# A change to a kernel

A Trainium2 kernel in Tile. Each change is traced through the code before it is run; then its result is given, and at the end why.

## The inputs

From the reference program:

~~~python
D_MODEL = 1024
BATCH = 1
SEQ = 512
DEPTH = 1
DEC_BATCH = 8
DEC_SEQ = 4
PAST_LEN = 4096
PAGE_SIZE = 128
N_META = 16
D_MIX = D_MODEL
D_MLSTM = D_MIX // 2
D_LRU = D_MIX - D_MLSTM
MLSTM_HEADS = 4
MLSTM_HEAD_DIM = D_MLSTM // MLSTM_HEADS
LRU_BLOCKS = 8
LRU_BLOCK_DIM = D_LRU // LRU_BLOCKS
CONV_WIDTH = 4
LRU_C = 8.0
CHUNK = 64
D_FF = ((8 * D_MODEL // 3 + 127) // 128) * 128
EPS = 1e-6
SPLITS = [D_MLSTM, 2 * D_MLSTM, 3 * D_MLSTM, 4 * D_MLSTM, 4 * D_MLSTM + MLSTM_HEADS,
          4 * D_MLSTM + 2 * MLSTM_HEADS, 4 * D_MLSTM + 2 * MLSTM_HEADS + D_LRU]
D_IN = 4 * D_MLSTM + 2 * MLSTM_HEADS + 2 * D_LRU
kernel_name = "hymba_mlstm_rglru_macaron_step"
~~~

The reference program's inputs, by name, type and shape:

~~~text
x_prompt: float32 [1, 512, 1024]
x_sample: float32 [8, 4, 1024]
state_mlstm_C: float32 [1, 8, 4, 128, 128]
state_mlstm_n: float32 [1, 8, 4, 128]
state_mlstm_m: float32 [1, 8, 4]
state_lru_h: float32 [1, 8, 512]
state_conv: float32 [1, 8, 3, 512]
meta_tokens: float32 [16, 1024]
g_ff1: float32 [1, 1024]
w_ff1_gate: float32 [1, 1024, 2816]
w_ff1_up: float32 [1, 1024, 2816]
w_ff1_down: float32 [1, 2816, 1024]
g_mix: float32 [1, 1024]
w_in: float32 [1, 1024, 3080]
b_gates: float32 [1, 8]
conv_w: float32 [1, 4, 512]
conv_b: float32 [1, 512]
w_rg_a: float32 [1, 8, 64, 64]
b_rg_a: float32 [1, 512]
w_rg_x: float32 [1, 8, 64, 64]
b_rg_x: float32 [1, 512]
lru_lambda: float32 [1, 512]
g_mlstm_out: float32 [1, 512]
g_lru_out: float32 [1, 512]
w_out: float32 [1, 1024, 1024]
g_ff2: float32 [1, 1024]
w_ff2_gate: float32 [1, 1024, 2816]
w_ff2_up: float32 [1, 1024, 2816]
w_ff2_down: float32 [1, 2816, 1024]
g_final: float32 [1024]
~~~

## The kernel

This version passes the check below.

~~~python
from contextlib import ExitStack
import concourse.bass as bass
import concourse.tile as tile
from concourse import mybir
from concourse._compat import with_exitstack
F32 = mybir.dt.float32
F32R = mybir.dt.float32r
AF = mybir.ActivationFunctionType
ALU = mybir.AluOpType
PSUM = bass.MemoryType.PSUM
P = 128
KD = 8
KF = 22
T = 560
C16 = 16
TQ = T - C16
NP = 528
NB = 8
H = 4
EPS = 1e-6
NEG = -1e30
G1, GM, G2, GF = 0, 8, 16, 24
CW = 32
CB = 48
BA = 52
BX = 56
LAM = 60
GH = 64
GL = 68
CS = 72
H0 = 168
N0 = 200
NCONST = 232
WO = (0, 512, 912, 1184, 1328, 1344)
WTOT = 1376
T0 = (16, 128, 256, 384, 512)
KROWS = (128, 128, 128, 128, 16, 32)
O_HP, O_HS, O_CP, O_CS, O_NP, O_NS = 0, 4, 36, 48, 144, 148
NOUT = 180
@with_exitstack
def hymba_step(ctx, tc, xT, wgu1, wdn1, win, wout, wgu2, wdn2, consts, small, c0t, wrg,
               y, o_small, o_m, o_cp, o_cs):
    nc = tc.nc
    act, dve, pool, pe = nc.scalar, nc.vector, nc.gpsimd, nc.tensor
    cst = ctx.enter_context(tc.tile_pool(name="cst", bufs=1))
    xsp = ctx.enter_context(tc.tile_pool(name="xsp", bufs=1))
    wp = ctx.enter_context(tc.tile_pool(name="wp", bufs=3))
    tp = ctx.enter_context(tc.tile_pool(name="tp", bufs=5))
    psm = ctx.enter_context(tc.tile_pool(name="psm", bufs=3, space=PSUM))
    psa = ctx.enter_context(tc.tile_pool(name="psa", bufs=2, space=PSUM))
    chunks = []
    def ff_chunks(wgu, wdn):
        for f in range(KF):
            chunks.append((wgu[f, 0], 1024))
            chunks.append((wgu[f, 1], 1024))
        for d in range(KD):
            for c, n in ((0, 1024), (1024, 1024), (2048, 768)):
                chunks.append((wdn[d, :, c:c + n], n))
    ff_chunks(wgu1, wdn1)
    for i in range(25):
        chunks.append((win[i], 1024))
    for d in range(KD):
        chunks.append((wout[d], 1024))
    ff_chunks(wgu2, wdn2)
    ready = {}
    state = {"emit": 0, "use": 0}
    AHEAD = 2
    def w_tiles(i):
        raw = wp.tile([P, 1024], F32, tag="raw", name="raw")
        hi = wp.tile([P, 1024], F32R, tag="hi", name="whi")
        lo = wp.tile([P, 1024], F32R, tag="lo", name="wlo")
        ready[i] = (hi, lo)
        return raw, hi, lo
    def w_part(i, t, c, n):
        raw, hi, lo = t
        nc.sync.dma_start(raw[:, c:c + n], chunks[i][0][:, c:c + n])
        act.copy(hi[:, c:c + n], raw[:, c:c + n])
        dve.tensor_tensor(lo[:, c:c + n], raw[:, c:c + n], hi[:, c:c + n], op=ALU.subtract)
    def prep_to(i):
        while state["emit"] <= min(i, len(chunks) - 1):
            j = state["emit"]
            w_part(j, w_tiles(j), 0, chunks[j][1])
            state["emit"] += 1
    def next_w():
        i = state["use"]
        state["use"] += 1
        prep_to(i + AHEAD)
        return ready.pop(i)
    def split_mm(ps, w, ks, xh, xl, c0, first, last, hfs=(0, 1), wk=None):
        wh, wl = w
        n = (T - c0) // 2
        for j, k in enumerate(ks):
            kk = k if wk is None else wk[j]
            ws = slice(kk * P, (kk + 1) * P)
            for i, (a, b) in enumerate(((wh, xh), (wh, xl), (wl, xh))):
                for hf in hfs:
                    pe.matmul(ps[:, hf, :n], a[:, ws], b[k][:, c0 + hf * n:c0 + hf * n + n],
                              start=first and j == 0 and i == 0,
                              stop=last and j == len(ks) - 1 and i == 2)
    def mm_tile(name="ps"):
        return psm.tile([P, 2, 512], F32, tag="mm", name=name)
    def aux_tile(name="aux"):
        return psa.tile([P, 512], F32, tag="aux", name=name)
    def halves(ap, n):
        return ap.rearrange("p (a b) -> p a b", a=2, b=n)
    X = cst.tile([P, KD, T], F32, name="X")
    C = cst.tile([P, NCONST], F32, name="C")
    sm = cst.tile([H, 10], F32, name="sm")
    eps_c = cst.tile([P, 1], F32, name="eps_c")
    pool.memset(eps_c, EPS)
    one_m = {}
    for n in (1024, 512, 128, 1):
        one_m[n] = cst.tile([P, P], F32, name=f"ones{n}")
        pool.memset(one_m[n], 1.0 / n)
    osm = cst.tile([P, NOUT], F32, name="osm")
    om = cst.tile([H, 9], F32, name="om")
    dum = cst.tile([P, 1], F32, name="dum")
    def new_xs():
        hi = [xsp.tile([P, T], F32R, tag=f"xh{k}", name=f"xh{k}") for k in range(KD)]
        lo = [xsp.tile([P, T], F32R, tag=f"xl{k}", name=f"xl{k}") for k in range(KD)]
        return hi, lo
    def newton(r, v, t, c=0.0):
        dve.scalar_tensor_tensor(t, v, c, r, op0=ALU.add, op1=ALU.mult)
        dve.scalar_tensor_tensor(t, t, -0.5, r, op0=ALU.mult, op1=ALU.mult)
        dve.scalar_tensor_tensor(r, t, 1.5, r, op0=ALU.add, op1=ALU.mult)
    def rsqrt(r, v, t):
        act.activation(r, v, AF.Abs_reciprocal_sqrt, bias=eps_c)
        newton(r, v, t, EPS)
    def tmp(name="tmp"):
        return tp.tile([P, T], F32, tag="t", name=name)
    class Norm:
        def __init__(self, gcol, c0):
            self.g, self.c0 = gcol, c0
            self.acc = cst.tile([P, T], F32, tag="acc", name="acc")
            self.r = cst.tile([P, T], F32, tag="r", name="r")
            self.hi = self.lo = None
        def split(self, d):
            c0 = self.c0
            if d == 0:
                self.hi, self.lo = new_xs()
            x = X[:, d, c0:]
            g = C[:, self.g + d:self.g + d + 1]
            act.activation(self.hi[d][:, c0:], x, AF.Identity, scale=g)
            dve.scalar_tensor_tensor(self.lo[d][:, c0:], x, g, self.hi[d][:, c0:].bitcast(F32),
                                     op0=ALU.mult, op1=ALU.subtract)
        def square(self, d):
            c0 = self.c0
            x = X[:, d, c0:]
            if d == 0:
                act.activation(self.acc[:, c0:], x, AF.Square)
            else:
                s = tmp("sq")
                act.activation(s[:, c0:], x, AF.Square)
                pool.tensor_tensor(self.acc[:, c0:], self.acc[:, c0:], s[:, c0:], op=ALU.add)
        def add(self, d):
            self.split(d)
            self.square(d)
        def finish(self):
            c0 = self.c0
            n = (T - c0) // 2
            t = tmp("rn")
            for hf in range(2):
                o = slice(c0 + hf * n, c0 + hf * n + n)
                ps = aux_tile("psn")
                pe.matmul(ps[:, :n], one_m[1024], self.acc[:, o], start=True, stop=True)
                rsqrt(self.r[:, o], ps[:, :n], t[:, o])
            return self.r
    def ffn_up(nrm, c0, hh, hl, f, pg, pu, r):
        n = (T - c0) // 2
        t, u = tmp("t"), tmp("u")
        tv, uv, rv = t[:, c0:], u[:, c0:], r[:, c0:]
        dve.tensor_tensor(halves(tv, n), pg[:, :, :n], halves(rv, n), op=ALU.mult)
        act.activation(tv, tv, AF.Silu)
        dve.tensor_tensor(halves(uv, n), pu[:, :, :n], halves(rv, n), op=ALU.mult)
        dve.tensor_tensor(uv, uv, tv, op=ALU.mult)
        act.copy(hh[f][:, c0:], uv)
        dve.tensor_tensor(hl[f][:, c0:], uv, hh[f][:, c0:], op=ALU.subtract)
    CK = [(0, 8), (8, 16), (16, 22)]
    def down_mm(ps, w3, hh, hl, c0, hfs=(0, 1), ck=CK):
        for c, (a, b) in enumerate(ck):
            w = next_w() if w3 is None else w3[c]
            split_mm(ps, w, range(a, b), hh, hl, c0, a == 0, b == KF, hfs, range(b - a))
    def h_tiles(hp):
        return ([hp.tile([P, T], F32R, name=f"hh{f}") for f in range(KF)],
                [hp.tile([P, T], F32R, name=f"hl{f}") for f in range(KF)])
    def resid(ps, d, c0, hfs=(0, 1)):
        n = (T - c0) // 2
        xv = halves(X[:, d, c0:], n)[:, hfs[0]:hfs[-1] + 1]
        dve.scalar_tensor_tensor(xv, ps[:, hfs[0]:hfs[-1] + 1, :n], 0.5, xv, op0=ALU.mult, op1=ALU.add)
    n1 = Norm(G1, 0)
    nc.sync.dma_start(C, consts)
    nc.sync.dma_start(X[:, 0, :], xT[0])
    act.activation(dum, eps_c, AF.Identity)
    wt = [w_tiles(i) for i in range(3)]
    state["emit"] = 3
    with tc.tile_pool(name="hp1", bufs=1) as hp:
        hh, hl = h_tiles(hp)
        p3 = [mm_tile("pg"), mm_tile("pu"), mm_tile("pg")]
        have_x, have_w, done = -1, [0, 0, 0], [0, 0, 0]
        for kind, j in (("w", 0), ("x", 0), ("x", 1), ("w", 1), ("x", 2), ("w", 2), ("x", 3), ("w", 0), ("x", 4),
                        ("w", 1), ("x", 5), ("w", 2), ("x", 6), ("x", 7)):
            if kind == "w":
                w_part(j, wt[j], have_w[j] * P, 512)
                have_w[j] += 4
            else:
                if j:
                    nc.sync.dma_start(X[:, j, :], xT[j])
                n1.split(j)
                n1.square(j)
                have_x = j
            if (kind, j) == ("x", 7):
                r = n1.finish()
            for i in range(3):
                ks = range(done[i], min(have_x + 1, have_w[i]))
                if ks:
                    split_mm(p3[i], ready[i], ks, n1.hi, n1.lo, 0, ks[0] == 0, ks[-1] == KD - 1)
                    done[i] = ks[-1] + 1
        nc.sync.dma_start(sm, small)
        for i in range(3):
            next_w()
        for f in range(KF):
            pg, pu = (p3[0], p3[1]) if f == 0 else (p3[2] if f == 1 else mm_tile("pg"), mm_tile("pu"))
            if f > 1:
                split_mm(pg, next_w(), range(KD), n1.hi, n1.lo, 0, True, True)
            if f > 0:
                split_mm(pu, next_w(), range(KD), n1.hi, n1.lo, 0, True, True)
            ffn_up(n1, 0, hh, hl, f, pg, pu, r)
        nm = Norm(GM, 0)
        for d in range(KD):
            ps = mm_tile("pd")
            down_mm(ps, None, hh, hl, 0)
            resid(ps, d, 0)
            nm.add(d)
    n2 = Norm(G2, C16)
    mixer(tc, dict(locals()))
    with tc.tile_pool(name="hp2", bufs=1) as hp:
        hh, hl = h_tiles(hp)
        r = None
        for f in range(KF):
            pg, pu = mm_tile("pg"), mm_tile("pu")
            split_mm(pg, next_w(), range(KD), n2.hi, n2.lo, C16, True, True)
            if r is None:
                r = n2.finish()
            split_mm(pu, next_w(), range(KD), n2.hi, n2.lo, C16, True, True)
            ffn_up(n2, C16, hh, hl, f, pg, pu, r)
        act.activation(dum, hl[KF - 1][:, C16:C16 + 1].bitcast(F32), AF.Abs_reciprocal_sqrt)
        acc = cst.tile([P, T], F32, tag="acc", name="acc")
        rf = cst.tile([P, T], F32, tag="r", name="rf")
        g = [C[:, GF + d:GF + d + 1] for d in range(KD)]
        def out_square(d, hf):
            x, o = X[:, d, C16 + 272 * hf:C16 + 272 * hf + 272], slice(272 * hf, 272 * hf + 272)
            if d == 0:
                act.activation(acc[:, o], x, AF.Square)
            else:
                s = tmp("sq")
                act.activation(s[:, :272], x, AF.Square)
                if d == KD - 1:
                    act.activation(x, x, AF.Identity, scale=g[d])
                    return s
                pool.tensor_tensor(acc[:, o], acc[:, o], s[:, :272], op=ALU.add)
            act.activation(x, x, AF.Identity, scale=g[d])
        for d in range(KD - 2):
            ps = mm_tile("pd")
            down_mm(ps, None, hh, hl, C16)
            resid(ps, d, C16)
            for hf in range(2):
                out_square(d, hf)
        nx = len(chunks) - 3
        prep_to(nx - 1)
        wh, wl = new_xs()
        w7, ck7 = [], []
        for c, (a, b) in enumerate(CK):
            raw = wp.tile([P, 1024], F32, tag="raw", name="raw")
            nc.sync.dma_start(raw[:, :(b - a) * P], chunks[nx + c][0])
            for k in range(a, b, 4):
                n = min(4, b - k)
                src = raw[:, (k - a) * P:(k - a + n) * P]
                hi, lo = wh[len(w7)], wl[len(w7)]
                act.copy(hi[:, :n * P], src)
                dve.tensor_tensor(lo[:, :n * P], src, hi[:, :n * P], op=ALU.subtract)
                w7.append((hi, lo))
                ck7.append((k, k + n))
        w67 = ([ready.pop(nx - 3 + i) for i in range(3)], w7)
        pd = [mm_tile("pd6"), mm_tile("pd7")]
        for hf in range(2):
            for j in range(2):
                down_mm(pd[j], w67[j], hh, hl, C16, (hf,), (CK, ck7)[j])
                resid(pd[j], KD - 2 + j, C16, (hf,))
                last = out_square(KD - 2 + j, hf)
            ps = aux_tile("psf")
            o = slice(272 * hf, 272 * hf + 272)
            pe.matmul(ps[:, :272], one_m[1024], acc[:, o], start=True, stop=False)
            pe.matmul(ps[:, :272], one_m[1024], last[:, :272], start=False, stop=True)
            rsqrt(rf[:, o], ps[:, :272], tmp("rn")[:, :272])
            for d in range(KD):
                x = X[:, d, C16 + 272 * hf:C16 + 272 * hf + 272]
                eng = pool if d in (2, 5) else dve
                eng.tensor_tensor(x, x, rf[:, o], op=ALU.mult)
            for a, b in ((0, 4), (4, 8)):
                nc.sync.dma_start(y[a:b, :, o].rearrange("d p t -> p d t"),
                                  X[:, a:b, C16 + 272 * hf:C16 + 272 * hf + 272])
@with_exitstack
def mixer(ctx, tc, e):
    nc = tc.nc
    act, dve, pool, pe = nc.scalar, nc.vector, nc.gpsimd, nc.tensor
    C, X, sm, om, osm, one_m = e["C"], e["X"], e["sm"], e["om"], e["osm"], e["one_m"]
    nm, n2 = e["nm"], e["n2"]
    mm_tile, aux_tile, halves = e["mm_tile"], e["aux_tile"], e["halves"]
    next_w, split_mm, newton = e["next_w"], e["split_mm"], e["newton"]
    eps_c = e["eps_c"]
    mp = ctx.enter_context(tc.tile_pool(name="mix", bufs=1))
    dp = ctx.enter_context(tc.tile_pool(name="rows", bufs=1, space=bass.MemoryType.DRAM))
    def slot(name="slot", dtype=F32):
        return mp.tile([P, 592], dtype, tag="s", name=name, bufs=24)
    ident = mp.tile([P, P], F32, name="ident")
    pool.memset(ident, 0.0)
    pool.affine_select(out=ident, in_=ident, compare_op=ALU.not_equal, fill=1.0, base=0,
                       pattern=[[-1, P]], channel_multiplier=1)
    cmask = mp.tile([P, P], F32, name="cmask")
    pool.memset(cmask, 0.0)
    pool.affine_select(out=cmask, in_=cmask, compare_op=ALU.is_ge, fill=NEG, base=0,
                       pattern=[[1, P]], channel_multiplier=-1)
    smask = mp.tile([32, NB, 4], F32, name="smask")
    pool.memset(smask, 0.0)
    pool.affine_select(out=smask, in_=smask, compare_op=ALU.is_ge, fill=NEG, base=0,
                       pattern=[[4, NB], [1, 4]], channel_multiplier=-1)
    pool.affine_select(out=smask, in_=smask, compare_op=ALU.is_ge, fill=NEG, base=0,
                       pattern=[[-4, NB], [0, 4]], channel_multiplier=1)
    seqm = mp.tile([96, NB], F32, name="seqm")
    pool.memset(seqm, 1.0)
    for i in range(3):
        sl = seqm[32 * i:32 * i + 32]
        pool.affine_select(out=sl, in_=sl, compare_op=ALU.is_ge, fill=0.0, base=0,
                           pattern=[[-4, NB]], channel_multiplier=1)
        pool.affine_select(out=sl, in_=sl, compare_op=ALU.is_ge, fill=0.0, base=3,
                           pattern=[[4, NB]], channel_multiplier=-1)
    keep = mp.tile([H, T], F32, name="keep")
    pool.memset(keep, 1.0)
    pool.memset(keep[:, 0:512].rearrange("p (a b) -> p a b", b=128)[:, :, 0:1], 0.0)
    pool.memset(keep[:, NP:].rearrange("p (a b) -> p a b", b=4)[:, :, 0:1], 0.0)
    lam = C[:, LAM:LAM + 4]
    lc = mp.tile([P, 8, 4], F32, name="lc")
    ab, ex, sp, nsp4, sp2, hba, hbx, lt = (lc[:, i, :] for i in range(8))
    act.activation(ab, lam, AF.Abs)
    act.activation(ex, ab, AF.Exp, scale=-1.0)
    log1p_series(dve, mp, ex, lt)
    dve.tensor_scalar(ab, lam, -1.0, 0.0, op0=ALU.mult, op1=ALU.max)
    dve.tensor_tensor(sp, ab, lt, op=ALU.add)
    dve.tensor_scalar(nsp4, sp, -4.0, None, op0=ALU.mult)
    dve.tensor_scalar(sp2, sp, 2.0, None, op0=ALU.mult)
    dve.tensor_scalar(hba, C[:, BA:BA + 4], 0.5, None, op0=ALU.mult)
    dve.tensor_scalar(hbx, C[:, BX:BX + 4], 0.5, None, op0=ALU.mult)
    gh2 = mp.tile([P, H], F32, name="gh2")
    dve.tensor_scalar(gh2, C[:, GH:GH + 4], 0.5, None, op0=ALU.mult)
    wrg = mp.tile([P, 2, 4, P], F32, name="wrg")
    pool.memset(wrg, 0.0)
    for g in range(2):
        for hf in range(2):
            nc.scalar.dma_start(wrg[64 * hf:64 * hf + 64, g, :, 64 * hf:64 * hf + 64], e["wrg"][g, hf])
    ps = mm_tile("pgate")
    split_mm(ps, next_w(), range(KD), nm.hi, nm.lo, 0, True, True)
    r = nm.finish()
    def row(name):
        return slot(name)[:H, :T]
    ig, lf, t1, t2 = row("ig"), row("lf"), row("t1"), row("t2")
    gfull = slot("gfull")
    gf = gfull[32:32 + H, :T]
    dve.tensor_tensor(halves(ig, 280), ps[0:H, :, :280], halves(r[0:H, :], 280), op=ALU.mult)
    dve.tensor_tensor(halves(gf, 280), ps[32:32 + H, :, :280], halves(r[32:32 + H, :], 280), op=ALU.mult)
    dve.tensor_scalar(ig, ig, sm[:, 0:1], None, op0=ALU.add)
    act.activation(t2, gf, AF.Identity)
    dve.tensor_scalar(t2, t2, sm[:, 1:2], None, op0=ALU.add)
    act.activation(t1, t2, AF.Abs)
    act.activation(t1, t1, AF.Exp, scale=-1.0)
    act.activation(t1, t1, AF.Ln, bias=1.0)
    dve.scalar_tensor_tensor(lf, t2, 0.0, t1, op0=ALU.min, op1=ALU.subtract)
    def seq(ap, j):
        return ap[:, NP:T].rearrange("p (b j) -> p b j", j=4)[:, :, j]
    m0 = sm[:, 2:10]
    d0, d1, mrow, beta = row("d0"), row("d1"), row("mrow"), row("beta")
    dve.tensor_copy(d0, lf)
    dve.memset(seq(d0, 0), NEG)
    dve.tensor_copy(d1, ig)
    dve.tensor_tensor(seq(d1, 0), seq(lf, 0), m0, op=ALU.add)
    dve.tensor_tensor(seq(d1, 0), seq(d1, 0), seq(ig, 0), op=ALU.max)
    dve.tensor_tensor_scan(mrow, d0, d1, 0.0, op0=ALU.add, op1=ALU.max)
    dve.tensor_tensor_scan(beta, keep, lf, 0.0, op0=ALU.mult, op1=ALU.add)
    A, Bc, E, WS = row("A"), row("Bc"), row("E"), row("WS")
    dve.tensor_tensor(A, beta, mrow, op=ALU.subtract)
    dve.tensor_tensor(Bc, ig, beta, op=ALU.subtract)
    act.activation(E, mrow, AF.Exp, scale=-1.0)
    dve.tensor_scalar(E, E, 1e17, None, op0=ALU.min)
    act.activation(E, E, AF.Square, scale=EPS ** 0.5)
    Wi = mp.tile([H, NB, 4], F32, name="Wi")
    dve.tensor_tensor(Wi, A[:, NP:T].rearrange("p (b j) -> p b j", j=4),
                      m0.unsqueeze(2).to_broadcast([H, NB, 4]), op=ALU.add)
    act.activation(Wi, Wi, AF.Exp)
    rows = dp.tile([3, H, TQ], F32, name="rows")
    nc.sync.dma_start(rows[0], A[:, C16:])
    nc.sync.dma_start(rows[1], E[:, C16:])
    nc.sync.dma_start(rows[2, :, :32], Wi.rearrange("p b j -> p (b j)"))
    dve.tensor_copy(om[:, 0:1], mrow[:, NP - 1:NP])
    dve.tensor_copy(om[:, 1:9], seq(mrow, 3))
    nc.sync.dma_start(e["o_m"], om)
    def blk3(ap, n):
        return ap.rearrange("p (a b) -> p a b", a=n, b=P)
    R1, R23 = row("R1"), row("R23")
    tot = beta[:, 0:384].rearrange("p (a b) -> p a b", b=P)[:, :, P - 1:P]
    dve.tensor_tensor(blk3(R1[:, :384], 3), blk3(Bc[:, :384], 3), tot.to_broadcast([H, 3, P]), op=ALU.add)
    dve.tensor_tensor(blk3(R23[:, :256], 2), blk3(R1[:, :256], 2),
                      tot[:, 1:3].to_broadcast([H, 2, P]), op=ALU.add)
    dve.tensor_scalar(R23[:, 256:384], R23[:, 0:128], beta[:, 383:384], None, op0=ALU.add)
    al = A[:, NP - 1:NP]
    dve.tensor_scalar(WS[:, 0:128], R23[:, 256:384], al, None, op0=ALU.add)
    dve.tensor_scalar(WS[:, 128:256], R23[:, 128:256], al, None, op0=ALU.add)
    dve.tensor_scalar(WS[:, 256:384], R1[:, 256:384], al, None, op0=ALU.add)
    dve.tensor_scalar(WS[:, 384:NP], Bc[:, 384:NP], al, None, op0=ALU.add)
    ws3 = mp.tile([H, 3, 32], F32, name="ws3")
    dve.tensor_tensor(ws3[:, 0, :].rearrange("p (b j) -> p b j", j=4),
                      Bc[:, NP:T].rearrange("p (b j) -> p b j", j=4),
                      seq(A, 3).unsqueeze(2).to_broadcast([H, NB, 4]), op=ALU.add)
    dve.tensor_copy(ws3[:, 1:3, :], ws3[:, 0:1, :].to_broadcast([H, 2, 32]))
    PAIR = {(0, 1): 4, (0, 2): 5, (0, 3): 6, (1, 2): 7, (1, 3): 8, (2, 3): 9}
    col = mp.tile([P, 18, H], F32, name="col")
    wm = mp.tile([96, H, NB], F32R, name="wm")
    def columns():
        pc = aux_tile("pcol")
        def to_col(i, src):
            n = src.shape[-1]
            pe.matmul(pc[:n, i * H:i * H + H], src, ident[:H, :H], start=True, stop=True)
        for b in range(4):
            to_col(b, Bc[:, b * P:b * P + P])
            to_col(10 + b, WS[:, b * P:b * P + P])
        to_col(4, R1[:, 0:128])
        to_col(7, R1[:, 128:256])
        to_col(9, R1[:, 256:384])
        to_col(5, R23[:, 0:128])
        to_col(8, R23[:, 128:256])
        to_col(6, R23[:, 256:384])
        to_col(14, Bc[:, 512:NP])
        to_col(15, WS[:, 512:NP])
        to_col(16, Bc[:, NP:T])
        to_col(17, ws3.rearrange("p a b -> p (a b)"))
        flat = col.rearrange("p a h -> p (a h)")
        dve.tensor_copy(flat[:, 0:10 * H], pc[:, 0:10 * H])
        dve.tensor_copy(flat[:16, 14 * H:15 * H], pc[:16, 14 * H:15 * H])
        dve.tensor_copy(flat[:32, 16 * H:17 * H], pc[:32, 16 * H:17 * H])
        act.activation(flat[:, 10 * H:14 * H], pc[:, 10 * H:14 * H], AF.Exp)
        act.activation(flat[:16, 15 * H:16 * H], pc[:16, 15 * H:16 * H], AF.Exp)
        act.activation(flat[:96, 17 * H:18 * H], pc[:96, 17 * H:18 * H], AF.Exp)
        wsp = mp.tile([96, H], F32R, name="wsp")
        dve.tensor_copy(wsp, col[:96, 17, :])
        dve.tensor_tensor(wsp[64:96, :], col[64:96, 17, :], wsp[64:96, :].bitcast(F32), op=ALU.subtract)
        dve.tensor_tensor(wm, wsp.bitcast(F32).unsqueeze(2).to_broadcast([96, H, NB]),
                          seqm.unsqueeze(1).to_broadcast([96, H, NB]), op=ALU.mult)
    def proj(c0):
        ps = mm_tile("pz")
        split_mm(ps, next_w(), range(KD), nm.hi, nm.lo, c0, True, True)
        return ps
    def evac(ps, c0, scale=None, name="z"):
        n = (T - c0) // 2
        o = slot(name)
        ov, rv = halves(o[:, :T - c0], n), halves(r[:, c0:], n)
        if scale is None:
            dve.tensor_tensor(ov, ps[:, :, :n], rv, op=ALU.mult)
        else:
            dve.scalar_tensor_tensor(ov, ps[:, :, :n], scale, rv, op0=ALU.mult, op1=ALU.mult)
        return o
    hlru = [None] * 4
    lacc = mp.tile([P, TQ], F32, name="lacc")
    U = 584
    def smp(ap, j0, j1):
        return ap[:, 531:587].rearrange("p (b j) -> p b j", j=7)[:, :, j0:j1]
    def lru(ct):
        ps = proj(0)
        xp = slot("xp")
        pool.memset(xp[:, 0:3], 0.0)
        pool.tensor_copy(smp(xp, 0, 3),
                         C[:, CS + 24 * ct:CS + 24 * ct + 24].rearrange("p (b j) -> p b j", j=3))
        dve.tensor_tensor(xp[:, 3:283], ps[:, 0, :280], r[:, :280], op=ALU.mult)
        dve.tensor_tensor(xp[:, 283:531], ps[:, 1, :248], r[:, 280:NP], op=ALU.mult)
        dve.tensor_tensor(smp(xp, 3, 7), ps[:, 1, 248:280].rearrange("p (b j) -> p b j", j=4),
                          r[:, NP:T].rearrange("p (b j) -> p b j", j=4), op=ALU.mult)
        pool.tensor_copy(osm[:, O_CP + 3 * ct:O_CP + 3 * ct + 3], xp[:, 528:531])
        pool.tensor_copy(osm[:, O_CS + 24 * ct:O_CS + 24 * ct + 24].rearrange("p (b j) -> p b j", j=3),
                         smp(xp, 4, 7))
        xc = slot("xc")
        w = lambda j: C[:, CW + 4 * ct + j:CW + 4 * ct + j + 1]
        dve.tensor_scalar(xc[:, :U], xp[:, 0:U], w(0), C[:, CB + ct:CB + ct + 1], op0=ALU.mult, op1=ALU.add)
        for j in range(1, 4):
            dve.scalar_tensor_tensor(xc[:, :U], xp[:, j:j + U], w(j), xc[:, :U], op0=ALU.mult, op1=ALU.add)
        th = []
        for g, hb in ((0, hba), (1, hbx)):
            yield
            pz = mm_tile("prg")
            for hf in range(2):
                pe.matmul(pz[:, hf, :292], wrg[:, g, ct, :], xc[:, hf * 292:hf * 292 + 292], start=True, stop=True)
            t = slot("th")
            act.activation(halves(t[:, :U], 292), pz[:, :, :292], AF.Tanh, bias=hb[:, ct:ct + 1], scale=0.5)
            th.append(t[:, :U])
        tr, ti = th
        a0, tt = slot("a0")[:, :U], slot("tt")[:, :U]
        act.activation(a0, tr, AF.Exp, bias=nsp4[:, ct:ct + 1], scale=nsp4[:, ct:ct + 1])
        act.activation(tt, tr, AF.Tanh, bias=sp2[:, ct:ct + 1], scale=sp2[:, ct:ct + 1])
        act.activation(tr, tt, AF.Sqrt)
        dve.tensor_scalar(a0, a0, 0.5, 0.5, op0=ALU.mult, op1=ALU.add)
        dve.scalar_tensor_tensor(tt, tt, 1.0, a0, op0=ALU.add, op1=ALU.mult)
        dve.scalar_tensor_tensor(a0, tt, 2.0, a0, op0=ALU.subtract, op1=ALU.mult)
        dve.scalar_tensor_tensor(ti, ti, 1.0, xc[:, :U], op0=ALU.add, op1=ALU.mult)
        pool.tensor_tensor(tr, tr, a0, op=ALU.mult)
        dve.scalar_tensor_tensor(ti, ti, -1.0, tr, op0=ALU.mult, op1=ALU.mult)
        dve.tensor_scalar(a0, a0, -2.0, -1.0, op0=ALU.mult, op1=ALU.add)
        def start(ap):
            return ap[:, 528:584].rearrange("p (b j) -> p b j", j=7)[:, :, 2]
        pool.memset(start(a0), 0.0)
        pool.tensor_copy(start(ti), C[:, H0 + 8 * ct:H0 + 8 * ct + 8])
        hs = slot("hs")
        dve.tensor_tensor_scan(hs[:, :U], a0, ti, 0.0, op0=ALU.mult, op1=ALU.add)
        hlru[ct] = hs
        pool.tensor_copy(osm[:, O_HP + ct:O_HP + ct + 1], hs[:, NP - 1:NP])
        pool.tensor_copy(osm[:, O_HS + 8 * ct:O_HS + 8 * ct + 8], smp(hs, 3, 4)[:, :, 0])
        sq = slot("lsq") if ct else lacc
        act.activation(sq[:, :512], hs[:, C16:NP], AF.Square)
        act.activation(sq[:, 512:TQ].rearrange("p (b j) -> p b j", j=4), smp(hs, 0, 4), AF.Square)
        if ct:
            pool.tensor_tensor(lacc, lacc, sq[:, :TQ], op=ALU.add)
    hn = [None] * H
    def head(h):
        c0 = mp.tile([P, NB, P], F32, tag="c0", name="c0", bufs=2)
        nc.scalar.dma_start(c0, e["c0t"][h])
        Ab, Eb = slot("Ab"), slot("Eb")
        Wb = mp.tile([P, NB, 4], F32, tag="Wb", name="Wb", bufs=2)
        nc.sync.dma_start(Ab[:, :TQ], rows[0, h].partition_broadcast(P))
        nc.sync.dma_start(Eb[:, :TQ], rows[1, h].partition_broadcast(P))
        nc.sync.dma_start(Wb.rearrange("p b j -> p (b j)"), rows[2, h, :32].partition_broadcast(P))
        kT = evac(proj(0), 0, 128 ** -0.5, "kT")
        yield
        qT = evac(proj(C16), C16, None, "qT")
        yield
        vT = evac(proj(0), 0, None, "vT")
        yield
        Am = slot("Am")
        pool.tensor_tensor(Am[:, 0:112], Ab[:, 0:112], cmask[:, 16:128], op=ALU.add)
        pool.tensor_tensor(blk3(Am[:, 112:496], 3), blk3(Ab[:, 112:496], 3),
                           cmask.unsqueeze(1).to_broadcast([P, 3, P]), op=ALU.add)
        pool.tensor_copy(Am[:, 496:512], Ab[:, 496:512])
        pool.tensor_tensor(Am[:16, 512:528], Ab[:16, 496:512], cmask[:16, :16], op=ALU.add)
        pool.tensor_tensor(Am[:32, 528:560], Ab[:32, 512:544], smask.rearrange("p b j -> p (b j)"), op=ALU.add)
        W = mp.tile([P, WTOT], F32, tag="W", name="W")
        def wexp(o, n, src, c, rows=P):
            act.activation(W[:rows, o:o + n], src[:rows], AF.Exp, bias=col[:rows, c, h:h + 1])
        for i in range(4):
            for j in range(i, 4):
                a = max(C16, 128 * j)
                b = 128 * (j + 1) if j < 3 else NP
                wexp(WO[i] + a - T0[i], b - a, (Am if i == j else Ab)[:, a - C16:b - C16], i if i == j else PAIR[i, j])
        wexp(WO[4], 16, Am[:, 512:528], 14, 16)
        wexp(WO[5], 32, Am[:, 528:560], 16, 32)
        kv3 = mp.tile([P, 2, 3, 32], F32, tag="kv3", name="kv3", bufs=2)
        pool.tensor_copy(kv3[:, 0], kT[:, NP:T].unsqueeze(1).to_broadcast([P, 3, 32]))
        pool.tensor_copy(kv3[:, 1], vT[:, NP:T].unsqueeze(1).to_broadcast([P, 3, 32]))
        pA, pB = mm_tile("pA"), aux_tile("pB")
        def score(dst, i):
            ks = kT[:, 128 * i:128 * i + KROWS[i]] if i < 4 else kT[:, 512:NP] if i == 4 else kT[:, NP:T]
            qs = qT[:, T0[i] - C16:512] if i < 5 else qT[:, 512:TQ]
            pe.matmul(dst, ks, qs, start=True, stop=True)
        score(pA[:, 0, :512], 0)
        score(pA[:, 1, :400], 1)
        score(pA[:16, 1, 400:416], 4)
        score(pA[:32, 1, 416:448], 5)
        score(pB[:, 0:272], 2)
        score(pB[:, 272:416], 3)
        for rws, src, o, n in ((P, pA[:, 0, :512], 0, 512), (P, pA[:, 1, :400], 512, 400),
                               (P, pB[:, :416], 912, 416), (16, pA[:16, 1, 400:416], 1328, 16),
                               (32, pA[:32, 1, 416:448], 1344, 32)):
            dve.tensor_tensor(W[:rws, o:o + n], src, W[:rws, o:o + n], op=ALU.mult)
        D = slot("D")
        pool.tensor_tensor(D[:, 112:512], W[:, 112:512], W[:, 512:912], op=ALU.add)
        pool.tensor_tensor(D[:, 240:512], D[:, 240:512], W[:, 912:1184], op=ALU.add)
        pool.tensor_tensor(D[:, 368:512], D[:, 368:512], W[:, 1184:1328], op=ALU.add)
        pool.tensor_tensor(D[:16, 496:512], D[:16, 496:512], W[:16, 1328:1344], op=ALU.add)
        K = mp.tile([P, 5, P], F32, tag="K", name="K", bufs=1)
        V = mp.tile([P, 5, 132], F32, tag="V", name="V", bufs=2)
        V5 = mp.tile([32, P], F32, tag="V5", name="V5", bufs=2)
        K5s = mp.tile([96, P], F32R, tag="K5s", name="K5s", bufs=2)
        V5s = mp.tile([96, P], F32R, tag="V5s", name="V5s", bufs=2)
        v5w = mp.tile([96, P], F32, tag="v5w", name="v5w", bufs=1)
        pool.memset(V[:, :, 128:129], 1.0)
        for src, dst, j in ((vT, V, 1), (kT, K, 0)):
            pt, pt2 = aux_tile("pt"), aux_tile("pt2")
            for i in range(4):
                pe.transpose(pt[:, 128 * i:128 * i + 128], src[:, 128 * i:128 * i + 128], ident)
            pe.transpose(pt2[:16, 0:128], src[:, 512:NP], ident)
            pe.transpose(pt2[:96, 128:256], kv3[:, j].rearrange("p a b -> p (a b)"), ident)
            act.copy(dst[:, 0:4, :P], blk3(pt, 4))
            act.copy(dst[:16, 4, :P], pt2[:16, 0:128])
            if j:
                act.copy(V5, pt2[:32, 128:256])
                act.activation(v5w, pt2[:96, 128:256], AF.Identity, scale=col[:96, 17, h:h + 1])
                act.copy(V5s, v5w)
                dve.tensor_tensor(V5s[64:96], v5w[64:96], V5s[64:96].bitcast(F32), op=ALU.subtract)
            else:
                act.copy(K5s, pt2[:96, 128:256])
                dve.tensor_tensor(K5s[32:64], pt2[32:64, 128:256], K5s[32:64].bitcast(F32), op=ALU.subtract)
        Vm = mp.tile([96, NB, P], F32R, tag="Vm", name="Vm")
        dve.tensor_tensor(Vm, V5s.bitcast(F32).unsqueeze(1).to_broadcast([96, NB, P]),
                          seqm.unsqueeze(2).to_broadcast([96, NB, P]), op=ALU.mult)
        yield
        qw = mp.tile([P, NB, 4], F32, tag="qw", name="qw", bufs=2)
        qn = mp.tile([P, NB, 4], F32, tag="qn", name="qn", bufs=2)
        pool.tensor_tensor(qw, qT[:, 512:TQ].rearrange("p (b j) -> p b j", j=4), Wb, op=ALU.mult)
        n0 = C[:, N0 + 8 * h:N0 + 8 * h + 8]
        pool.tensor_tensor(qn, qw, n0.unsqueeze(2).to_broadcast([P, NB, 4]), op=ALU.mult)
        pn, pd = mm_tile("pn"), aux_tile("pden")
        for i in range(5):
            a = T0[i] - C16
            pe.matmul(pn[:, 0, a:512], V[:KROWS[i], i, :P], W[:KROWS[i], WO[i]:WO[i] + 512 - a],
                      start=i == 0, stop=i == 4)
        pe.matmul(pn[:, 1, 0:32], V5, W[:32, WO[5]:WO[5] + 32], start=True, stop=False)
        for b in range(NB):
            pe.matmul(pn[:, 1, 4 * b:4 * b + 4], c0[:, b, :], qw[:, b, :], start=False, stop=b == NB - 1)
        pe.matmul(pd[:, 0:112], one_m[1], W[:, 0:112], start=True, stop=True)
        pe.matmul(pd[:, 112:512], one_m[1], D[:, 112:512], start=True, stop=True)
        pe.matmul(pn[:, 1, 64:96], one_m[1][:32, :], W[:32, WO[5]:WO[5] + 32], start=True, stop=False)
        pe.matmul(pn[:, 1, 64:96], one_m[1], qn.rearrange("p b j -> p (b j)"), start=False, stop=True)
        sq, dd, rs, o = slot("sq"), slot("dd"), slot("rs"), slot("hn")
        act.activation(sq[:, :512], pn[:, 0, :], AF.Square)
        act.activation(sq[:, 512:TQ], pn[:, 1, :32], AF.Square)
        act.activation(dd[:, :512], pd, AF.Square, scale=EPS ** 0.5)
        act.activation(dd[:, 512:TQ], pn[:, 1, 64:96], AF.Square, scale=EPS ** 0.5)
        act.copy(o[:, :512], pn[:, 0, :])
        act.copy(o[:, 512:TQ], pn[:, 1, :32])
        dve.tensor_tensor(dd[:, :TQ], dd[:, :TQ], Eb[:, :TQ], op=ALU.max)
        dve.tensor_tensor(K[:, 0:4, :], K[:, 0:4, :], col[:, 10:14, h:h + 1].to_broadcast([P, 4, P]), op=ALU.mult)
        dve.tensor_scalar(K[:16, 4, :], K[:16, 4, :], col[:16, 15, h:h + 1], None, op0=ALU.mult)
        yield
        pv, pv2 = aux_tile("pv"), aux_tile("pv2")
        pe.matmul(pv[:, :272], one_m[128], sq[:, 0:272], start=True, stop=True)
        pe.matmul(pv2[:, :272], one_m[128], sq[:, 272:TQ], start=True, stop=True)
        dve.tensor_tensor(dd[:, :272], pv[:, :272], dd[:, :272], op=ALU.add)
        dve.tensor_tensor(dd[:, 272:TQ], pv2[:, :272], dd[:, 272:TQ], op=ALU.add)
        act.activation(rs[:, :TQ], dd[:, :TQ], AF.Abs_reciprocal_sqrt)
        newton(rs[:, :TQ], dd[:, :TQ], slot("nt")[:, :TQ])
        dve.scalar_tensor_tensor(o[:, :TQ], o[:, :TQ], gh2[:, h:h + 1], rs[:, :TQ], op0=ALU.mult, op1=ALU.mult)
        hn[h] = o
        yield
        px = mm_tile("px")
        for hf in range(2):
            pe.matmul(px[:, hf, :], K5s, Vm[:, 4 * hf:4 * hf + 4, :].rearrange("p b e -> p (b e)"),
                      start=True, stop=True)
        pool.tensor_tensor(c0, c0, Wb[:, :, 3:4].to_broadcast([P, NB, P]), op=ALU.mult)
        cf = c0.rearrange("p (a b) e -> p a (b e)", a=2)
        dve.tensor_tensor(cf, cf, px, op=ALU.add)
        nc.sync.dma_start(e["o_cs"][h], c0)
        py = aux_tile("py")
        pe.matmul(py[:, 256:264], K5s, wm[:, h, :], start=True, stop=True)
        ns = osm[:, O_NS + 8 * h:O_NS + 8 * h + 8]
        dve.tensor_tensor(ns, n0, Wb[:, :, 3], op=ALU.mult)
        dve.tensor_tensor(ns, ns, py[:, 256:264], op=ALU.add)
        for i in range(5):
            pe.matmul(py[:, 0:129], K[:KROWS[i], i, :], V[:KROWS[i], i, 0:129], start=i == 0, stop=i == 4)
        cp = mp.tile([P, P], F32, tag="cp", name="cp", bufs=2)
        act.copy(cp, py[:, :P])
        dve.tensor_copy(osm[:, O_NP + h:O_NP + h + 1], py[:, P:P + 1])
        nc.sync.dma_start(e["o_cp"][h], cp)
    yg = [None] * 4
    def gate_lru(ct):
        o = evac(proj(C16), C16, None, "yg")
        act.activation(o[:, :TQ], o[:, :TQ], AF.Gelu_apprx_tanh)
        yg[ct] = o
        if rl:
            mix_lru(ct)
    mh, ml = [None] * 8, [None] * 8
    def mix_split(k, o):
        mh[k], ml[k] = slot("mh", F32R), slot("ml", F32R)
        act.copy(mh[k][:, C16:T], o[:, :TQ])
        dve.tensor_tensor(ml[k][:, C16:T], o[:, :TQ], mh[k][:, C16:T].bitcast(F32), op=ALU.subtract)
    rl = []
    def norm_lru():
        pl, px = aux_tile("pl"), aux_tile("pl2")
        rr, t = slot("rl"), slot("rlt")
        for i, ps in enumerate((pl, px)):
            o = slice(272 * i, 272 * i + 272)
            pe.matmul(ps[:, :272], one_m[512], lacc[:, o], start=True, stop=True)
            act.activation(rr[:, o], ps[:, :272], AF.Abs_reciprocal_sqrt, bias=eps_c)
            newton(rr[:, o], ps[:, :272], t[:, o], EPS)
        rl.append(rr)
        for ct in range(4):
            if yg[ct] is not None:
                mix_lru(ct)
    def mix_lru(ct):
        hs = hlru[ct]
        g = C[:, GL + ct:GL + ct + 1]
        lh = slot("lh")
        dve.scalar_tensor_tensor(lh[:, :512], hs[:, C16:NP], g, rl[0][:, :512], op0=ALU.mult, op1=ALU.mult)
        dve.scalar_tensor_tensor(lh[:, 512:TQ].rearrange("p (b j) -> p b j", j=4), smp(hs, 0, 4), g,
                                 rl[0][:, 512:TQ].rearrange("p (b j) -> p b j", j=4), op0=ALU.mult, op1=ALU.mult)
        o = yg[ct]
        dve.tensor_tensor(o[:, :TQ], o[:, :TQ], lh[:, :TQ], op=ALU.mult)
        mix_split(4 + ct, o)
    def gate_head(h):
        o = evac(proj(C16), C16, None, "o")
        act.activation(o[:, :TQ], o[:, :TQ], AF.Tanh, scale=0.5)
        dve.scalar_tensor_tensor(o[:, :TQ], o[:, :TQ], 1.0, hn[h][:, :TQ], op0=ALU.add, op1=ALU.mult)
        mix_split(h, o)
    heads, lrus = [head(h) for h in range(H)], [lru(ct) for ct in range(4)]
    def go(what, i):
        next((heads if what in "kqvSNFG" else lrus)[i], None)
    plan = ["k0 q0 v0 x0", columns, "k1 S0 x1 N0 a0 q1 b0 F0 v1 G0",
            "x2 S1 a1 k2 N1 b1 q2 F1 a2 v2 G1 b2 x3 S2 k3 N2 a3 q3 F2 b3 v3 G2 o0 S3 y0 N3 o1 F3 y1", norm_lru,
            "G3 y2 y3 o2 o3"]
    for part in plan:
        if callable(part):
            part()
            continue
        for what, i in part.split():
            if what == "o":
                gate_head(int(i))
            elif what == "y":
                gate_lru(int(i))
            else:
                go(what, int(i))
    nc.sync.dma_start(e["o_small"], osm)
    order = [4, 5, 6, 7, 0, 1, 2, 3]
    for d in range(KD):
        ps = mm_tile("po")
        split_mm(ps, next_w(), order, mh, ml, C16, True, True)
        xv = halves(X[:, d, C16:], 272)
        dve.tensor_tensor(xv, ps[:, :, :272], xv, op=ALU.add)
        n2.add(d)
def log1p_series(dve, mp, x, out):
    s = mp.tile([P, 3, 4], F32, name="l1p")
    z, z2, acc = s[:, 0, :], s[:, 1, :], s[:, 2, :]
    dve.tensor_scalar(z, x, 2.0, None, op0=ALU.add)
    dve.reciprocal(z, z)
    dve.tensor_tensor(z, z, x, op=ALU.mult)
    dve.tensor_tensor(z2, z, z, op=ALU.mult)
    n = 8
    dve.tensor_scalar(acc, z2, 0.0, 2.0 / (2 * n + 1), op0=ALU.mult, op1=ALU.add)
    for k in range(n - 1, -1, -1):
        dve.tensor_tensor(acc, acc, z2, op=ALU.mult)
        dve.tensor_scalar(acc, acc, 2.0 / (2 * k + 1), None, op0=ALU.add)
    dve.tensor_tensor(out, acc, z, op=ALU.mult)
def kernel(**inputs):
    import numpy as np
    import concourse.bacc as bacc
    from concourse.bass_utils import run_bass_kernel_spmd
    a = {k: np.asarray(v) for k, v in inputs.items()}
    f = np.ascontiguousarray
    def ff(gate, up, down):
        g, u = (w[0].reshape(KD, P, KF, P).transpose(2, 1, 0, 3).reshape(KF, 1, P, 1024) for w in (gate, up))
        dn = down[0].reshape(KF, P, KD, P).transpose(2, 1, 0, 3).reshape(KD, P, KF * P)
        return f(np.concatenate([g, u], axis=1)), f(dn)
    x = np.concatenate([a["meta_tokens"], a["x_prompt"][0], a["x_sample"].reshape(32, 1024)], axis=0)
    wi = a["w_in"][0]
    gates = np.zeros((1024, P), wi.dtype)
    gates[:, 0:4] = wi[:, 2048:2052]
    gates[:, 32:36] = wi[:, 2052:2056]
    base = dict(q=0, k=512, v=1024, o=1536, x=2056, y=2568)
    tiles = [gates]
    for what, i in "k0 q0 v0 x0 k1 x1 q1 v1 x2 k2 q2 v2 x3 k3 q3 v3 o0 y0 o1 y1 y2 y3 o2 o3".split():
        c = base[what] + P * int(i)
        tiles.append(wi[:, c:c + P])
    win = np.stack(tiles).reshape(25, KD, P, P).transpose(0, 2, 1, 3).reshape(25, P, 1024)
    wout = a["w_out"][0].reshape(KD, P, KD, P).transpose(2, 1, 0, 3).reshape(KD, P, 1024)
    def vec(v, n):
        return v.reshape(n, P).T
    consts = np.concatenate([
        vec(a["g_ff1"], 8), vec(a["g_mix"], 8), vec(a["g_ff2"], 8), vec(a["g_final"], 8),
        a["conv_w"][0].reshape(4, 4, P).transpose(2, 1, 0).reshape(P, 16),
        vec(a["conv_b"], 4), vec(a["b_rg_a"], 4), vec(a["b_rg_x"], 4), vec(a["lru_lambda"], 4),
        vec(a["g_mlstm_out"], 4), vec(a["g_lru_out"], 4),
        a["state_conv"][0].reshape(NB, 3, 4, P).transpose(3, 2, 0, 1).reshape(P, 96),
        a["state_lru_h"][0].reshape(NB, 4, P).transpose(2, 1, 0).reshape(P, 32),
        a["state_mlstm_n"][0].transpose(2, 1, 0).reshape(P, 32)], axis=1)
    bg = a["b_gates"][0]
    small = np.concatenate([bg[0:4, None], bg[4:8, None], a["state_mlstm_m"][0].T], axis=1)
    c0t = a["state_mlstm_C"][0].transpose(1, 3, 0, 2)
    wrg = np.stack([a[n][0].reshape(4, 2, 64, 64).transpose(1, 2, 0, 3) for n in ("w_rg_a", "w_rg_x")])
    wgu1, wdn1 = ff(a["w_ff1_gate"], a["w_ff1_up"], a["w_ff1_down"])
    wgu2, wdn2 = ff(a["w_ff2_gate"], a["w_ff2_up"], a["w_ff2_down"])
    arrays = dict(xT=x.T.reshape(KD, P, T), wgu1=wgu1, wdn1=wdn1, win=win, wout=wout, wgu2=wgu2, wdn2=wdn2,
                  consts=consts, small=small, c0t=c0t, wrg=wrg)
    arrays = {"in_" + k: f(v) for k, v in arrays.items()}
    outs = dict(y=(KD, P, TQ), o_small=(P, NOUT), o_m=(H, 9), o_cp=(H, P, P), o_cs=(H, P, NB, P))
    nc = bacc.Bacc("TRN2", target_bir_lowering=False, num_devices=1)
    args = [nc.dram_tensor(k, v.shape, mybir.dt.from_np(v.dtype), kind="ExternalInput").ap() for k, v in arrays.items()]
    args += [nc.dram_tensor("out_" + k, s, F32, kind="ExternalOutput").ap() for k, s in outs.items()]
    with tile.TileContext(nc, schedule_with_timeline_sim=True) as tc:
        hymba_step(tc, *args)
    res = run_bass_kernel_spmd(nc, [arrays], core_ids=[0]).results[0]
    got = {k: np.asarray(res["out_" + k]) for k in outs}
    yt = got["y"].reshape(1024, TQ).T
    s = got["o_small"]
    chan = lambda v: v.reshape(P, 4, -1).transpose(2, 1, 0)
    return (f(yt[:512])[None], f(yt[512:]).reshape(NB, 4, 1024),
            f(got["o_cp"].transpose(0, 2, 1))[None, None],
            f(s[:, O_NP:O_NP + 4].T)[None, None],
            f(got["o_m"][:, 0])[None, None],
            f(chan(s[:, O_HP:O_HP + 4]).reshape(1, 1, 512)),
            f(chan(s[:, O_CP:O_CP + 12]).reshape(1, 1, 3, 512)),
            f(got["o_cs"].transpose(2, 0, 3, 1))[None],
            f(s[:, O_NS:O_NS + 32].reshape(P, 4, NB).transpose(2, 1, 0))[None],
            f(got["o_m"][:, 1:9].T)[None],
            f(chan(s[:, O_HS:O_HS + 32]).reshape(1, NB, 512)),
            f(chan(s[:, O_CS:O_CS + 96]).reshape(1, NB, 3, 512)))
~~~

## The check

Each version is built for the chip and then run in the instruction-level simulator with its race detector on. The run must end, and the outputs must be finite and agree with the reference within bounds. A version can fail by a data race, a semaphore race, a deadlock, NaN or inf, wrong values, a read of memory that it has not written, or a refusal by the build. The simulator fills memory that was never written with NaN and refuses most reads of bytes that still belong to an earlier tile. Tile gives a tile its slot at its first write; tiles of one tag take their slots in the order in which the code first writes them, while other ready work may be reordered; a deadlock over slots is found when the kernel is built.

## Change 1, to the kernel above

~~~diff
--- before.py
+++ after.py
@@ -188,43 +188,45 @@
         xv = halves(X[:, d, c0:], n)[:, hfs[0]:hfs[-1] + 1]
         dve.scalar_tensor_tensor(xv, ps[:, hfs[0]:hfs[-1] + 1, :n], 0.5, xv, op0=ALU.mult, op1=ALU.add)
     n1 = Norm(G1, 0)
-    nc.sync.dma_start(C, consts)
+    nc.sync.dma_start(C[:, :8], consts[:, :8])
     nc.sync.dma_start(X[:, 0, :], xT[0])
     act.activation(dum, eps_c, AF.Identity)
-    wt = [w_tiles(i) for i in range(3)]
-    state["emit"] = 3
+    wt = [w_tiles(i) for i in range(2)]
+    state["emit"] = 2
     with tc.tile_pool(name="hp1", bufs=1) as hp:
         hh, hl = h_tiles(hp)
-        p3 = [mm_tile("pg"), mm_tile("pu"), mm_tile("pg")]
-        have_x, have_w, done = -1, [0, 0, 0], [0, 0, 0]
-        for kind, j in (("w", 0), ("x", 0), ("x", 1), ("w", 1), ("x", 2), ("w", 2), ("x", 3), ("w", 0), ("x", 4),
-                        ("w", 1), ("x", 5), ("w", 2), ("x", 6), ("x", 7)):
+        p2 = [mm_tile("pg"), mm_tile("pu")]
+        have_x, have_w, done = -1, [0, 0], [0, 0]
+        for kind, j, n in (("w", 0, 2), ("x", 0, 0), ("x", 1, 0), ("w", 1, 2), ("x", 2, 0), ("w", 0, 2), ("x", 3, 0),
+                           ("w", 1, 2), ("x", 4, 0), ("w", 0, 4), ("x", 5, 0), ("w", 1, 4), ("x", 6, 0), ("x", 7, 0)):
             if kind == "w":
-                w_part(j, wt[j], have_w[j] * P, 512)
-                have_w[j] += 4
+                w_part(j, wt[j], have_w[j] * P, n * P)
+                have_w[j] += n
             else:
                 if j:
                     nc.sync.dma_start(X[:, j, :], xT[j])
                 n1.split(j)
                 n1.square(j)
                 have_x = j
-            if (kind, j) == ("x", 7):
-                r = n1.finish()
-            for i in range(3):
+            for i in range(2):
                 ks = range(done[i], min(have_x + 1, have_w[i]))
                 if ks:
-                    split_mm(p3[i], ready[i], ks, n1.hi, n1.lo, 0, ks[0] == 0, ks[-1] == KD - 1)
+                    split_mm(p2[i], ready[i], ks, n1.hi, n1.lo, 0, ks[0] == 0, ks[-1] == KD - 1)
                     done[i] = ks[-1] + 1
         nc.sync.dma_start(sm, small)
-        for i in range(3):
+        nc.sync.dma_start(C[:, 8:], consts[:, 8:])
+        for i in range(2):
             next_w()
         for f in range(KF):
-            pg, pu = (p3[0], p3[1]) if f == 0 else (p3[2] if f == 1 else mm_tile("pg"), mm_tile("pu"))
-            if f > 1:
+            pg, pu = p2 if f == 0 else (mm_tile("pg"), None)
+            if f > 0:
                 split_mm(pg, next_w(), range(KD), n1.hi, n1.lo, 0, True, True)
-            if f > 0:
+                if f == 1:
+                    r = n1.finish()
+                    ffn_up(n1, 0, hh, hl, 0, *p2, r)
+                pu = mm_tile("pu")
                 split_mm(pu, next_w(), range(KD), n1.hi, n1.lo, 0, True, True)
-            ffn_up(n1, 0, hh, hl, f, pg, pu, r)
+                ffn_up(n1, 0, hh, hl, f, pg, pu, r)
         nm = Norm(GM, 0)
         for d in range(KD):
             ps = mm_tile("pd")
@@ -706,8 +708,8 @@
     heads, lrus = [head(h) for h in range(H)], [lru(ct) for ct in range(4)]
     def go(what, i):
         next((heads if what in "kqvSNFG" else lrus)[i], None)
-    plan = ["k0 q0 v0 x0", columns, "k1 S0 x1 N0 a0 q1 b0 F0 v1 G0",
-            "x2 S1 a1 k2 N1 b1 q2 F1 a2 v2 G1 b2 x3 S2 k3 N2 a3 q3 F2 b3 v3 G2 o0 S3 y0 N3 o1 F3 y1", norm_lru,
+    plan = ["k0 q0 v0 x0 k1", columns, "S0 x1 a0 q1 N0 b0 v1 F0",
+            "x2 S1 G0 a1 k2 N1 b1 q2 F1 a2 v2 G1 b2 x3 S2 k3 N2 a3 q3 F2 b3 v3 G2 o0 S3 y0 N3 o1 F3 y1", norm_lru,
             "G3 y2 y3 o2 o3"]
     for part in plan:
         if callable(part):
~~~

### Trace

1. The diff, hunk by hunk.
- The load of `C` is split into columns 0:8 and 8:, the second part issued after the priming loop.
- Primed weight chunks go from three to two (`wt`, `state["emit"]`, `ready`; tags raw/hi/lo of `wp`, 3 slots each). Primed PSUM tiles go from `p3` to `p2` (tag "mm", 3 slots of two banks).
- The priming list gets part widths n of 2, 2, 4 k-blocks. `n1.finish()` moves out of it.
- The FFN loop: f=0 only binds `p2`; f=1 runs `pg`, then `finish` (aux tile, tag "r"), then the FFN-up for f=0, then allocates `pu`.
- The mixer plan: `k1` moves before `columns`; `N0` goes after `q1`; `v1` goes before `F0`; `G0` moves from before `x2` to after `S1`. This touches tags "s", "mm", "aux", "K", "V", "Vm", "W", "c0".

2. Are the gains written before use? `n1.split(j)` reads `C[:, self.g + d:...]` with `G1 = 0`, so columns 0 to 7, which `nc.sync.dma_start(C[:, :8], consts[:, :8])` writes. The next reader is `nm.add` at columns 8 to 15, after `C[:, 8:]` is written in code order. `eps_c` has its own memset. Tile generates the waits. Closed.

3. Priming by hand, with (have_x+1, have_w).
- w0: (0, [2,0]), empty. x0: chunk 0 runs k=0 with start. x1: k=1.
- w1: chunk 1 runs k=0,1 with start. x2: chunk 0 has range(2,2), empty.
- w0 to 4: k=2. x3: k=3. w1 to 4: chunk 1 runs k=2,3. x4: empty.
- w0 to 8: k=4. x5: k=5. w1 to 8: chunk 1 runs k=4,5. x6: both k=6. x7: both k=7, and stop is set.

Each group therefore starts once and stops once, over all eight k. Each half `ps[:, hf]` is its own 2 KiB bank, so one start does not clear the other's bits. `w_part` writes columns 0:256, 256:512, 512:1024, which covers 1024. Closed.

4. Chunk order. The two `next_w()` calls pop chunks 0 and 1 and emit chunks 2 and 3. f=1 pops chunk 2 for `pg` (`wgu[1,0]`) and chunk 3 for `pu` (`wgu[1,1]`). Chunk 3 reuses the slot of chunk 0, whose matmuls are already in the code above. At f=21 the last pair is 42, 43, then the down chunks. The count agrees.

5. PSUM at f=1: does `pu` wait on something behind it? `p2` and `pg` hold all three mm slots. `ffn_up(n1, 0, hh, hl, 0, *p2, r)` is coded before the first write of `pu`, needs only `r` and `p2`, and its reads free `p2`. `finish` uses an aux tile, which is free here. `hh[0]` is written exactly once, since the general FFN-up is inside `if f > 0`. For f=2 and f=21 the flow is ordinary. Closed.

6. Projection order in the plan: k0 q0 v0 x0 k1, x1 q1 v1, x2 k2 q2 v2 x3 k3 q3 v3 o0 y0 o1 y1, y2 y3 o2 o3. The `win` string reads the same. Each generator still sees k, q, v, S, N, F, G in turn, since S0 N0 F0 are followed by G0. `columns` precedes S0, the first reader of `col`. Closed.

7. Does the early `k1` overfill the 24 "s" slots? Still needed at that point are Bc, WS, R1, R23, the head-0 tiles Ab, Eb, kT, qT, vT, and xc: ten. Head 1 adds Ab, Eb, kT, giving thirteen. Tag "c0" has two slots, for heads 0 and 1. The third, c0 of head 2, is first written at k2, after G0's last access. Closed.

8. G0 now follows S1: what crosses it? S1 makes a new `K`: `K = mp.tile([P, 5, P], F32, tag="K", name="K", bufs=1)`. G0 still reads head 0's `K`: `pe.matmul(py[:, 0:129], K[:KROWS[i], i, :], V[...])`. One slot is asked to hold two live tiles. `V`, `V5`, `K5s`, `V5s` have two slots and are safe. `W` has one, but its last head-0 reader is in N0, before S1. `Vm` has one slot and is read by G0's `px`.

9. Can the scheduler escape by running G0 early? Reordering is allowed for ready work, so the question is whether G0 needs a slot queued behind S1. G0's `py = aux_tile("py")` uses tag "aux", 2 slots. First writes of that tag in code order are: S1's pB, then pt and pt2 for the V pass, then pt and pt2 for the K pass, then G0's py. `x2` uses only an mm tile, and `a1`/`N1` come later.

10. Trip through the two aux slots.
- pB of S1 is freed by the multiplications into W.
- pt and pt2 of the V pass are evacuated into `V`, `V5`, `v5w`. `V` has its second slot and `v5w` of head 0 is finished, so both slots free.
- pt of the K pass takes one slot. Its reader is `act.copy(dst[:, 0:4, :P], blk3(pt, 4))` with dst = head 1's `K`, which has no slot until head 0's `K` is released.
- pt2 of the K pass takes the other. Its reader `act.copy(dst[:16, 4, :P], pt2[:16, 0:128])` also writes that `K`.

Both aux slots are held by tiles whose reads wait for head 1's `K`. py is first written by `pe.matmul(py[:, 256:264], K5s, wm[:, h, :], ...)` and must wait for one of them. Head 0's `K` is released only after py's five matmuls. The cycle is K(1) waits for K(0), K(0) waits for py, py waits for pt or pt2, and those wait for K(1).

11. Could py come before the K-pass pt? No: tiles of one tag take slots in the order the code writes them. Could Vm alone cause the cycle? `px` is an mm tile. pA of S1 is freed by its multiplications, so px can be given a slot and Vm(0) released. That part would only delay S1. The K/aux cycle does not depend on timing.

12. Later heads: `G1` stays before `S2`, and `G2` before `S3`, so K turns over there without crossing. Only head 0 to head 1 is affected.

13. Weighing: the FFN priming, the split load of `C`, the projection order and the early `k1` all close. The one fault is `S1 G0` with `K` at bufs=1 and two aux slots. It holds on every allowed order and is met when slots are assigned during the build, before any value exists. The forecast is a deadlock over slots.

Verdict before the run: it deadlocks (chance of passing: 4 in 100).

### Result

The version deadlocked.

~~~text
DeadlockException: Deadlock detected!
Tile V_5573 (needed by I-5578, InstMemset from kernel.py::590) is waiting for a slot of tag 'V' (without tag= or offset=, a tile's tag is its name) of pool 'mix' (bufs=2); all of that tag's slots are held by V_4696, V_5100.
Tile K_5099 (needed by I-5128, InstTensorCopy from kernel.py::597) is waiting for a slot of tag 'K' (without tag= or offset=, a tile's tag is its name) of pool 'mix' (bufs=1); all of that tag's slots are held by K_4695.
Tile c0_5607 (needed by I-5608, InstDMACopy from kernel.py::532) is waiting for a slot of tag 'c0' (without tag= or offset=, a tile's tag is its name) of pool 'mix' (bufs=2); all of that tag's slots are held by c0_4561, c0_5158.
Tile py_5140 (needed by I-5141, InstMatmult from kernel.py::658) is waiting for a slot of tag 'aux' of pool 'psa' (bufs=2); all of that tag's slots are held by pt2_5121, pt_5120.
Tile W_5538 (needed by I-5540, InstActivation from kernel.py::553) is waiting for a slot of tag 'W' (without tag= or offset=, a tile's tag is its name) of pool 'mix' (bufs=1); all of that tag's slots are held by W_5065.
Tile prg_5356 (needed by I-5357, InstMatmult from kernel.py::499) is waiting for a slot of tag 'mm' of pool 'psm' (bufs=3); all of that tag's slots are held by pn_5227, prg_5260, pz_5287.
Tile whi_5466 (needed by I-5469, InstTensorCopy from kernel.py::77) is waiting for a slot of tag 'hi' of pool 'wp' (bufs=3); all of that tag's slots are held by whi_5168, whi_5289, whi_5363.
Tile raw_5811 (needed by I-5814, InstDMACopy from kernel.py::76) is waiting for a slot of tag 'raw' (without tag= or offset=, a tile's tag is its name) of pool 'wp' (bufs=3); all of that tag's slots are held by raw_5465, raw_5616, raw_5715.
If the tiles on a line above must be live at the same time, raise bufs= for their tag or give some of them another tag.
  line 791, in kernel: with tile.TileContext(nc, schedule_with_timeline_sim=True) as tc:
~~~

## Trying a fix

Steps 8 to 10 found this fault: K_5099 is head 1's K, K_4695 head 0's, and py_5140 waits on pt_5120 and pt2_5121. The plan must finish G0 before S1; swapping those two words needs no extra SBUF and leaves x2 ahead of G0.

~~~diff
--- before.py
+++ after.py
@@ -710,5 +710,5 @@
         next((heads if what in "kqvSNFG" else lrus)[i], None)
     plan = ["k0 q0 v0 x0 k1", columns, "S0 x1 a0 q1 N0 b0 v1 F0",
-            "x2 S1 G0 a1 k2 N1 b1 q2 F1 a2 v2 G1 b2 x3 S2 k3 N2 a3 q3 F2 b3 v3 G2 o0 S3 y0 N3 o1 F3 y1", norm_lru,
+            "x2 G0 S1 a1 k2 N1 b1 q2 F1 a2 v2 G1 b2 x3 S2 k3 N2 a3 q3 F2 b3 v3 G2 o0 S3 y0 N3 o1 F3 y1", norm_lru,
             "G3 y2 y3 o2 o3"]
     for part in plan:
~~~

With G0 ahead of S1, py takes an aux slot after pv and pv2, whose readers are in F0, and head 0's K is released before head 1's is written. G0 calls no proj, so the weight order stays. The risk is a second fault hidden by the early k1 or the new priming: the "s" tiles stay well under 24 there, and the mm tiles turn over in code order. No pool grows, so a pass is likely. Chance of passing: 93 in 100.

The patched version passed the check.

The pass confirms that the swap cures the deadlock; the patched version was not run on a chip. It gives up only the coding of S1 ahead of G0; the rest of change 1 passes with it, though no run tested those hunks alone. "The plan must finish G0 before S1" is too strong: `bufs=2` for tag `K` would, by the code, also break the ring, at 2560 more bytes per partition, if the pool has room; no run tried it.

## Why change 1 failed

The deciding rule is that tiles of one tag take slots in code order of first write, which the check's text states. Under it no reordering of ready work can bring G0's `py` ahead of S1's aux tiles. The kernel before the change had the same `K` and aux counts, protected by `v1 G0` ahead of `x2 S1`.

On a chip. The build stops while the instructions are being ordered, so no program exists and nothing reaches a chip.

The trace in hindsight. The forecast was right, and steps 8 to 10 decided it. Step 11's side doubt about `Vm` is settled too: neither Vm nor G0's px is among the waiting tiles.

The patched version passes with the split load of `C`, the two-chunk priming, the order of `finish` after `pg` at f=1 and the early `k1`. So the check accepts together what steps 2 to 7 closed.

To carry over. When stages of interleaved generators are reordered, check each tag for a new tile that must take the slot of an old tile and whose first write now precedes the old tile's last read; with one slot, any two tiles in turn are such a pair. Then check whether the old tile's remaining work needs a slot held by, or queued behind, tiles that wait for the new tile.
